# A change to a kernel

A Trainium2 kernel in raw Bass. Each change is traced through the code before it is run; then its result is given, and at the end why.

## The inputs

From the reference program:

~~~python
D_MODEL = 1024
BATCH = 1
SEQ = 2048
DEPTH = 1
EPS = 1e-6
HEAD_DIM = 64
GLA_HEADS = 4
GLA_DK = 48
GLA_DV = 96
GLA_WIDTH = GLA_HEADS * GLA_DV
GLA_GATE_RANK = 16
GLA_GATE_TEMP = 16.0
GLA_CHUNK = 64
LRU_WIDTH = 256
LRU_BLOCKS = 8
LRU_BLOCK = LRU_WIDTH // LRU_BLOCKS
LRU_C = 8.0
LRU_CONV = 4
SWA_HEADS = 6
SWA_WIDTH = SWA_HEADS * HEAD_DIM
DILATED_PATTERNS = ((128, 1), (512, 4), (2048, 16))
SWA_BLOCK = 128
ROPE_THETA = 500000.0
ROPE_DIM = HEAD_DIM // 4
MIX_WIDTH = GLA_WIDTH + LRU_WIDTH + SWA_WIDTH
FFN_DIM = 2816
FFN_CONV = 3
IN_SPLITS = (GLA_HEADS * GLA_DK, GLA_HEADS * GLA_DK, GLA_WIDTH, GLA_WIDTH, GLA_GATE_RANK,
             LRU_WIDTH, LRU_WIDTH, SWA_WIDTH, SWA_WIDTH, SWA_WIDTH)
IN_COLS = sum(IN_SPLITS)
kernel_name = 'hymba_style_gla_rglru_dilated_swa_trunk'
_drawn_inputs = setup_inputs
def setup_inputs(seed: int = 0) -> dict:
    key = jax.random.key(seed)
    ks = jax.random.split(key, 22)
    a0 = jax.random.uniform(ks[12], (DEPTH, LRU_WIDTH), jnp.float32, minval=0.9, maxval=0.999)
    a_base = a0 ** (1.0 / LRU_C)
    lru_lambda = jnp.log(a_base) - jnp.log1p(-a_base)
    return {
        'x': jax.random.normal(ks[0], (BATCH, SEQ, D_MODEL), jnp.float32),
        'norm_mix': _gain(ks[1], (DEPTH, D_MODEL)),
        'w_in': _normal(ks[2], (DEPTH, D_MODEL, IN_COLS), D_MODEL ** -0.5),
        'gla_w_gate': _normal(ks[3], (DEPTH, GLA_GATE_RANK, GLA_HEADS * GLA_DK), GLA_GATE_RANK ** -0.5),
        'gla_b_gate': _normal(ks[4], (DEPTH, GLA_HEADS * GLA_DK), 0.1),
        'gla_norm': _gain(ks[5], (DEPTH, GLA_DV)),
        'lru_conv_w': _normal(ks[6], (DEPTH, LRU_CONV, LRU_WIDTH), LRU_CONV ** -0.5),
        'lru_conv_b': _normal(ks[7], (DEPTH, LRU_WIDTH), 0.02),
        'lru_w_a': _normal(ks[8], (DEPTH, LRU_BLOCKS, LRU_BLOCK, LRU_BLOCK), LRU_BLOCK ** -0.5),
        'lru_b_a': _normal(ks[9], (DEPTH, LRU_WIDTH), 0.1),
        'lru_w_x': _normal(ks[10], (DEPTH, LRU_BLOCKS, LRU_BLOCK, LRU_BLOCK), LRU_BLOCK ** -0.5),
        'lru_b_x': _normal(ks[11], (DEPTH, LRU_WIDTH), 0.1),
        'lru_lambda': lru_lambda,
        'lru_norm': _gain(ks[13], (DEPTH, LRU_WIDTH)),
        'swa_norm': _gain(ks[14], (DEPTH, SWA_WIDTH)),
        'w_out': _normal(ks[15], (DEPTH, MIX_WIDTH, D_MODEL), MIX_WIDTH ** -0.5),
        'norm_ffn': _gain(ks[16], (DEPTH, D_MODEL)),
        'ffn_w_up': _normal(ks[17], (DEPTH, D_MODEL, 2 * FFN_DIM), D_MODEL ** -0.5),
        'ffn_conv_w': _normal(ks[18], (DEPTH, FFN_CONV, 2 * FFN_DIM), FFN_CONV ** -0.5),
        'ffn_conv_b': _normal(ks[19], (DEPTH, 2 * FFN_DIM), 0.02),
        'ffn_w_down': _normal(ks[20], (DEPTH, FFN_DIM, D_MODEL), FFN_DIM ** -0.5),
        'norm_final': _gain(ks[21], (D_MODEL,)),
    }
def setup_inputs(seed=0):
    import zlib
    import numpy as np
    out = dict(_drawn_inputs(seed))
    spreads = {}
    factors = {'gla_b_gate': 4.209, 'lru_b_a': 5.98, 'lru_b_x': 4.622, 'ffn_conv_b': 4.633}
    for name, (base, spread) in spreads.items():
        noise = np.random.default_rng([zlib.crc32(name.encode()), seed]).standard_normal(out[name].shape)
        drawn = base * np.exp(spread * noise) if base else spread * noise
        out[name] = __import__('jax').numpy.asarray(drawn.astype(out[name].dtype))
    for name, factor in factors.items():
        out[name] = (out[name] * factor).astype(out[name].dtype)
    return out
~~~

## The kernel

This version passes the check below. Parts that the changes do not touch are left out, as marked.

~~~python
from contextlib import ExitStack
import numpy as np
import concourse.bass as bass
from concourse import mybir
F32 = mybir.dt.float32
F32R = mybir.dt.float32r
BF16 = mybir.dt.bfloat16
ALU = mybir.AluOpType
ACT = mybir.ActivationFunctionType
AX = mybir.AxisListType
P = 128
D = 1024
KT = D // P
S = 2048
NB = 512
BLOCKS = S // NB
EPS = 1e-6
T_BI, T_BG, T_AQ, T_AK, T_AV, T_AR, T_CQ, T_CK, T_CV = 0, 2, 4, 6, 8, 11, 14, 17, 20
TILES = 23
# ... lines 20 to 24 left out
CH = 128
CHUNKS = S // CH
# ... lines 27 to 34 left out
PROJECTS = TILES * BLOCKS
FIRST = 2 * BLOCKS
LR_AT = [12 + 7 * b for b in range(BLOCKS)]
GL_AT = [45 + 11 * c // 4 for c in range(CHUNKS)]
GL_TURN_AT = [min(max(GL_AT[c] + 5, 54 + c), PROJECTS - 2) for c in range(CHUNKS)]
FRONT_ORIGIN = 165888
STAGED_AT = FRONT_ORIGIN - 12288
# ... lines 42 to 47 stand in the diff
ROTATE = [i ^ 8 if i < 16 else i for i in range(32)]
def free_semaphores(nc, used):
    nc.clear_and_free_semaphores(used)
# ... lines 51 to 59 left out
    return last
def three_passes(pe, out, w_hi, w_lo, x_hi, x_lo, first, last, resumed=False):
    pe.matmul(out, w_hi, x_hi, start=first, stop=False, skip_group_check=resumed)
# ... lines 63 to 69 stand in the diff
        def sb(name, shape, dt=F32):
            return ctx.enter_context(nc.sbuf_tensor(name, shape, dt))
        def sem(name):
            used.append(nc.alloc_semaphore(name))
            return used[-1]
        x_hi = sb("ip_x_hi", [P, KT, S], F32R)
        x_lo = sb("ip_x_lo", [P, KT, S], F32R)
        w_hi = sb("ip_w_hi", [P, 2, KT, P], F32R)
        w_lo = sb("ip_w_lo", [P, 2, KT, P], F32R)
        w_raw = sb("ip_w_raw", [P, KT, P])
        staged = nc.alloc_sbuf_tensor_at("ip_staged", [P, 2, NB], F32, offset=STAGED_AT)
        sb("ip_staged_place", [P, 2, NB])
        rstd = sb("ip_rstd", [P, S])
        MAP = 62464
        sb("front_map", [P, MAP // 4])
        def placed(name, shape, offset, dt=F32):
            return nc.alloc_sbuf_tensor_at(name, shape, dt, offset=FRONT_ORIGIN + offset)
# ... lines 87 to 92 left out
        w_second = nc.alloc_sbuf_tensor_at("ip_w_second", [P, KT, P], F32, offset=STAGED_AT)
# ... lines 94 to 106 left out
        v_tok = placed("gl_v_tok", [P, AW], 22528)
        k_tok = placed("gl_k_tok", [P, GP, P], 24064)
        scores = placed("gl_scores", [P, GH, CH], 25088)
# ... lines 110 to 116 stand in the diff
        ss = placed("gl_ss", [P, 4, GH], 32640)
        gl_rstd = placed("gl_rstd", [P, 4, GH], 32704)
        lr_x = placed("lr_x", [P, LT, LTAPS - 1 + NB], 32768)
# ... lines 120 to 130 left out
        o_all = placed("gl_o_all", [P, 4, AW], 32768)
        square = placed("gl_square", [P, AW], 38912)
        o_n = placed("gl_o_n", [P, AW], 40448)
# ... lines 134 to 140 stand in the diff
        x_loaded = [sem(f"ip_x_loaded{i}") for i in range(X_RING)]
        x_first_loaded = [sem(f"ip_x_first_loaded{i}") for i in range(3)]
# ... lines 143 to 150 left out
        w_loaded = sem("ip_w_loaded")
        w_second_loaded = sem("ip_w_second_loaded")
        w_hi_ready = sem("ip_w_hi_ready")
        w_ready = sem("ip_w_ready")
        product_done = sem("ip_product_done")
# ... lines 156 to 194 left out
        z_copied = sem("gl_z_copied")
# ... lines 196 to 207 left out
        tok_ready = sem("gl_tok_ready")
        scores_done = sem("gl_scores_done")
        scores_ready = sem("gl_scores_ready")
# ... lines 211 to 213 left out
        o_ready = sem("gl_o_ready")
# ... lines 215 to 226 left out
        def blk(b):
            return slice(b * NB, (b + 1) * NB)
# ... lines 229 to 242 left out
        def wait_landed(engine, n):
            engine.wait_ge(stored[n % 2], 16 * (n // 2 + 2))
# ... lines 245 to 247 left out
        def _(sp):
# ... lines 249 to 266 left out
            def store(n):
# ... lines 268 to 274 left out
                sp.dma_start(proj_t[t][:, blk(b)], staged[:, n % 2, :]).then_inc(stored[n % 2], 16)
# ... lines 276 to 287 left out
            def lr_load_x(b):
# ... lines 289 to 294 left out
                else:
                    sp.wait_ge(lr_zeroed, 1)
                    sp.dma_start(lr_x[:, :, LTAPS - 1:], proj_t[T_BI:T_BI + LT, :, blk(0)].rearrange("g p s -> p g s")).then_inc(lr_x_in, 16)
            def lr_load_gate(b):
# ... lines 299 to 301 left out
                sp.dma_start(gate[:, :, :], proj_t[T_BG:T_BG + LT, :, blk(b)].rearrange("g p s -> p g s")).then_inc(lr_gate_in, 16)
# ... lines 303 to 311 left out
            def gl_load_low(j):
# ... lines 313 to 316 left out
                sp.dma_start(low_rank[:, j % 2, :], proj_t[T_AQ, :, at]).then_inc(low_loaded[j % 2], 16)
            def gl_load_qkv(j):
# ... lines 319 to 323 left out
                for dst, t, tiles in ((q_in, T_AQ, GP), (k_in, T_AK, GP), (v_in, T_AV, 3)):
                    sp.dma_start(dst[:, j % 2, :, :], proj_t[t:t + tiles, :, at].rearrange("g p s -> p g s")).then_inc(qkv_loaded[j % 2], 16)
            def gl_load_r(j):
                at = slice(j * CH, (j + 1) * CH)
# ... lines 328 to 332 left out
                sp.dma_start(r_in[:, j % 2, :, :], proj_t[T_AR:T_AR + 3, :, at].rearrange("g p s -> p g s")).then_inc(r_loaded[j % 2], 16)
# ... lines 334 to 336 left out
            def load_first_of_attention():
                sp.wait_ge(roped, BLOCKS * (T_CV - T_CQ))
                sp.wait_ge(lr_stored, 16 * BLOCKS)
                wait_landed(sp, BLOCKS * (T_CV - 1))
                sp.dma_start(idb[:, :], ident_bf).then_inc(first_in, 16)
# ... lines 342 to 347 stand in the diff
            sp.wait_ge(x_first_loaded[1], 16)
            load_weights(1)
# ... lines 350 to 354 left out
            for n in range(PROJECTS):
                for j in range(CHUNKS):
# ... lines 357 to 360 left out
                if n % 4 == 2 and 6 <= n and n // 4 + 2 < TILES:
# ... lines 362 to 373 left out
                for j in range(CHUNKS):
                    if n == GL_TURN_AT[j] + 1:
                        gl_store(j)
                    if n == GL_TURN_AT[j]:
# ... lines 378 to 383 stand in the diff
                    store(n - 1)
                if not is_rope(n):
                    store(n)
            sp.wait_ge(lr_stored, 16 * BLOCKS)
            for p in range(2):
                sp.wait_ge(gl_stored[p], 16 * CHUNKS // 2)
        @block.gpsimd
        def _(pool):
# ... lines 392 to 402 left out
            def square_outputs(j):
                pool.wait_ge(o_ready, j + 1)
# ... lines 405 to 418 left out
        def _(act):
            def weights_high(t, p, multiplied):
                if t == 1:
                    act.wait_ge(w_second_loaded, 16)
                else:
                    act.wait_ge(w_loaded, 16 * max(t, 1))
                if multiplied is not None:
                    act.wait_ge(product_done, multiplied)
# ... lines 427 to 527 left out
            def gl_tokens(j):
# ... lines 529 to 533 left out
                act.activation(k_tok[:, :, :], k_bank[:, 0:GP * P].rearrange("p (m k) -> p m k", m=GP), ACT.Copy).then_inc(tok_ready, 1)
            def gl_output(j):
# ... lines 536 to 543 left out
                ins.then_inc(o_ready, 1)
# ... lines 545 to 570 left out
            for n in range(FIRST, PROJECTS + 1):
# ... lines 572 to 596 left out
                        lr_std(b)
                for j in range(CHUNKS):
                    if n == GL_AT[j] - 3:
# ... lines 600 to 605 stand in the diff
            dve.memset(ones[:, :], 1.0).then_inc(consts_ready, 1)
            dve.memset(eps[:, :], EPS).then_inc(consts_ready, 1)
            def weights_low(t, p):
                dve.wait_ge(w_hi_ready, t + 1)
                dve.tensor_tensor(w_lo[:, p, :, :], raw_of(t)[:, :, :], w_hi[:, p, :, :].bitcast(F32),
                                  ALU.subtract).then_inc(w_ready, 1)
# ... lines 612 to 632 left out
            def drain(n):
                dve.wait_ge(product_done, n + 1)
                dve.wait_ge(stored[n % 2], 16 * (n // 2 + 1))
                at, bank, scale = staged[:, n % 2, :], banks[bank_of(n)][:, :], rstd[:, blk(place(n)[1])]
                if T_CQ <= place(n)[0] < T_CK:
                    dve.scalar_tensor_tensor(out=at, in0=bank, scalar=HD ** -0.5, in1=scale, op0=ALU.mult, op1=ALU.mult).then_inc(bank_free, 1)
                else:
                    dve.tensor_tensor(at, bank, scale, ALU.mult).then_inc(bank_free, 1)
# ... lines 641 to 809 left out
            for n in range(FIRST, PROJECTS + 1):
# ... lines 811 to 843 left out
                if n < PROJECTS:
                    drain(n)
                if n in GL_AT:
# ... lines 847 to 852 stand in the diff
            def begin(n):
                t, b = place(n)
                if n < FIRST:
                    if b == 0:
                        pe.wait_ge(w_ready, t + 1)
# ... lines 858 to 860 left out
                else:
                    if b == 0:
                        pe.wait_ge(w_ready, t + 1)
# ... lines 864 to 868 left out
            def project(n, first, last):
# ... lines 870 to 875 left out
                if last == KT:
                    ins.then_inc(product_done, 1)
            def sum_squares(b):
# ... lines 879 to 881 left out
                pe.matmul(banks[SUM_BANK[b]][:, :], ones[:, :], total[:, b % 2, :], start=True, stop=True).then_inc(sum_done, 1)
# ... lines 883 to 900 left out
            def gl_gate(j, turns):
# ... lines 902 to 905 left out
                else:
                    pe.wait_ge(z_copied, j)
                if turns:
                    pe.wait_ge(tok_ready, turns)
# ... lines 910 to 912 left out
            def gl_turn(j, gates):
                pe.wait_ge(factors_ready, j + 1)
                pe.wait_ge(z_copied, gates)
                if j:
                    pe.wait_ge(tok_ready, j)
# ... lines 918 to 935 left out
            def gl_update(j):
                pe.wait_ge(tok_ready, j + 1)
# ... lines 938 to 946 left out
            def gl_output(j, m):
                if m == 0:
                    pe.wait_ge(scores_ready, j + 1)
# ... lines 950 to 968 left out
            for n in range(PROJECTS):
# ... lines 970 to 992 left out
                    turns += 1
                    gl_inner(GL_AT.index(n))
# ... lines 995 to 1000 stand in the diff
SPAN = 128
TILES_0 = S // SPAN
DOUBLE = 8
FIRST_1 = TILES_0 + DOUBLE
TURNS = FIRST_1 + TILES_0
OW = HD + 1
ROW = HEADS * (OW + 1)
NEG = HEADS * OW
CW = HEADS * HD
# ... lines 1010 to 1012 left out
def attention_blocks():
# ... lines 1014 to 1017 left out
            yield 2, r, b
    for b in range(S // (DILATIONS[1] * SPAN)):
# ... lines 1020 to 1026 stand in the diff
        def sb(name, shape, dt=F32):
            return ctx.enter_context(nc.sbuf_tensor("at_" + name, shape, dt))
        def sem(name):
# ... lines 1030 to 1036 stand in the diff
        k_s = sb("k_s", [P, 2, GROUPS, 2 * SPAN])
# ... lines 1038 to 1044 stand in the diff
        inverse = sb("inverse", [P, HEADS, 1])
        o_f = sb("o_f", [P, 2, CW])
        squares = sb("squares", [P, CW])
        ss = sb("ss", [P, 2, 1])
        out = sb("out", [P, 2, GROUPS, NB])
        w_sums = sb("w_sums", [P, W_RING, 4, OC * P])
# ... lines 1051 to 1073 stand in the diff
        pt_odd = sem("pt_odd")
        vt_done = sem("vt_done")
        v_ready = sem("v_ready")
# ... lines 1077 to 1087 left out
        stored = [sem(f"stored{i}") for i in range(4)]
# ... lines 1089 to 1100 left out
        def blk(b):
            return slice(b * NB, (b + 1) * NB)
# ... lines 1103 to 1164 left out
        def _(sp):
            def load_one(b, a, t, landed):
                sp.dma_start(qkv[:, a, :, blk(b)], proj_t[t:t + GROUPS, :, blk(b)].rearrange("g p s -> p g s")).then_inc(landed[b], 16)
            def store_sums(i):
# ... lines 1169 to 1173 left out
                sp.dma_start(rows_of(o_scratch[0 if i < TILES_0 else 1], i), place_of(i)).then_inc(stored[i % 4], 16)
            def store_values(b):
                sp.wait_ge(v_ready, b + 1)
                sp.dma_start(v_scratch[b * SPAN:(b + 1) * SPAN, :], v_tok[:, v_slot(b), :, :].rearrange("p h d -> p (h d)")).then_inc(v_stored, 16)
# ... lines 1178 to 1188 left out
            def load_rows(j):
                m = j - TILES_0
                if j < FIRST_1:
                    for p in range(4):
                        sp.wait_ge(stored[p], stores_below(TILES_0, p))
                else:
                    needed = TILES_0 + 2 * (blocks[j][1] + 1)
                    for p in range(4):
                        sp.wait_ge(stored[p], stores_below(needed, p))
                if m >= R_RING:
                    sp.wait_ge(joined, m - R_RING + 1)
                sp.dma_start(rows[:, m % R_RING, 0:parts(j), :], rows_of(o_scratch[0 if j < FIRST_1 else 1], j)).then_inc(rows_in[m % R_RING], 16)
# ... lines 1201 to 1206 stand in the diff
            def store_weights(i):
                sp.wait_ge(w_summed, 4 * (i + 1))
                sp.dma_start(s_t[i], w_sums[:, i % W_RING, :, :]).then_inc(w_stored[i % W_RING], 16)
            def load_first_of_projection():
                for i in range(W_RING):
                    sp.wait_ge(w_stored[i], 16 * len(range(i, KP, W_RING)))
                sp.dma_start(w_raw[:, 0, :, 0:P], w_slabs[0, :, :, 0:P]).then_inc(w_first_loaded, 16)
                for k in range(4):
                    sp.dma_start(mix_in[:, k, :], mix_t[k, :, blk(0)]).then_inc(mix_loaded[k], 16)
                sp.dma_start(w_raw[:, 0, :, P:2 * P], w_slabs[0, :, :, P:2 * P]).then_inc(w_loaded[0], 16)
                sp.dma_start(mix_fifth[:, :], mix_t[4, :, blk(0)]).then_inc(mix_loaded[4], 16)
                sp.dma_start(w_raw[:, 1, :, :], w_slabs[1]).then_inc(w_loaded[1], 16)
# ... lines 1219 to 1228 stand in the diff
                load_one(b, 1, T_CK, qk_in)
                if b:
                    load_one(b, 2, T_CV, values_in)
            for j in range(TURNS):
# ... lines 1233 to 1259 left out
            for p in range(4):
                sp.wait_ge(stored[p], stores_below(FIRST_1, p))
        @block.gpsimd
        def _(pool):
            def stage(j):
                if j >= TILES_0 + 2:
                    pool.wait_ge(scores_ready, GROUPS * (j - 1))
# ... lines 1267 to 1269 left out
                if double(j):
                    for c in range(2):
                        pool.tensor_copy(k_s[:, j % 2, :, c * SPAN:(c + 1) * SPAN], tokens(1, j)[:, :, c, :]).then_inc(staged, 1)
                else:
                    pool.tensor_copy(k_s[:, j % 2, :, 0:SPAN], tokens_before(1, j)).then_inc(staged, 1)
                    pool.tensor_copy(k_s[:, j % 2, :, SPAN:2 * SPAN], tokens(1, j)).then_inc(staged, 1)
                    pool.tensor_copy(q_s[:, j % 2, :, 0:SPAN], tokens(0, j)).then_inc(staged, 1)
# ... lines 1277 to 1320 left out
        def _(act):
            def exps(j, g):
                act.wait_ge(max_ready, GROUPS * j + (g + 1))
                if j:
                    act.wait_ge(pt_done, GROUPS * j + (g - 2))
# ... lines 1326 to 1333 left out
            def turned_odd(i):
                act.wait_ge(pt_done, GROUPS * i + 2)
# ... lines 1336 to 1338 left out
            def take_values(b):
                act.wait_ge(vt_done, b + 1)
# ... lines 1341 to 1345 left out
                act.activation(v_tok[:, v_slot(b), :, 0:HD], v_bank[:, 0:CW].rearrange("p (h d) -> p h d", h=HEADS), ACT.Copy).then_inc(v_ready, 1)
            def stage_queries(j):
# ... lines 1348 to 1350 left out
                if j >= TILES_0 + 2:
                    act.wait_ge(scores_ready, GROUPS * (j - 1))
# ... lines 1353 to 1357 left out
            def norm(i):
# ... lines 1359 to 1364 left out
                act.activation(ss[:, i % 2, :], ss[:, i % 2, :], ACT.Ln, bias=eps[:, :], scale=1.0 / CW).then_inc(ln_ready, 1)
                act.wait_ge(ln_ready, f + 1)
# ... lines 1367 to 1373 stand in the diff
                    exps(j, 0)
                if j < FIRST_1:
                    exps(j, 1)
                if 0 <= j - 1 < TURNS:
                    turned_odd(j - 1)
                if FIRST_1 <= j < TURNS:
                    exps(j, 1)
                if j < TURNS:
                    exps(j, 2)
                if TILES_0 <= j - 1 < TURNS:
# ... lines 1384 to 1388 left out
                if j == TURNS + 1:
                    for k in range(4):
                        act.wait_ge(mix_loaded[k], 16)
                        act.activation(mix_even_hi[:, k, :], mix_in[:, k, :], ACT.Copy).then_inc(even_hi_ready, 1)
                if FIRST_1 <= j - 2 < TURNS:
                    norm(j - 2)
                if j == TURNS - 1:
                    act.wait_ge(w_first_loaded, 16)
                    act.activation(w_first[:, 0, :, :], w_raw[:, 0, :, 0:P], ACT.Copy).then_inc(first_hi_ready, 1)
        @block.vector
        def _(dve):
            dve.memset(eps[:, :], EPS).then_inc(cleared, 1)
            def maxima(j, g):
                dve.wait_ge(scores_ready, GROUPS * j + (g + 1))
# ... lines 1403 to 1407 left out
                if double(j):
                    dve.tensor_reduce(neg[:, j % 2, :, 2 * g:2 * g + 2].rearrange("p c h -> p h c"), at.rearrange("p h (c k) -> p h c k", c=2),
                                      AX.X, ALU.max, negate=True).then_inc(max_ready, 1)
                elif j < FIRST_1:
                    dve.tensor_reduce(neg[:, j % 2, 0, 2 * g:2 * g + 2], at[:, :, 0:width(j)], AX.X, ALU.max, negate=True).then_inc(max_ready, 1)
                else:
                    dve.wait_ge(probs_ready, GROUPS * (j - 1) + g + 1)
# ... lines 1415 to 1418 left out
                    ins.then_inc(max_ready, 1)
            def turned_even(i, g):
                dve.wait_ge(pt_done, GROUPS * i + (g + 1))
# ... lines 1422 to 1424 left out
            def find_low(i):
                m, n = i - TILES_0, parts(i)
                dve.wait_ge(rows_in[m % R_RING], 16 * (m // R_RING + 1))
                dve.wait_ge(max_ready, GROUPS * (i + 1))
                for p in (i % 2, i % 2 + 2):
                    dve.wait_ge(stored[p], stores_below(min(i, FIRST_1), p))
# ... lines 1431 to 1434 left out
            def take_sums(i):
                dve.wait_ge(o_done, i + 1)
                if i < TILES_0:
                    if i >= 4:
                        dve.wait_ge(stored[i % 4], 16 * (i // 4))
                    dve.tensor_copy(sums_at(i), o_pair[:, 0:1, 0:NEG]).then_inc(o_taken, 1)
                    dve.wait_ge(max_ready, GROUPS * (i + 1))
                    dve.tensor_copy(place_of(i)[:, 0, NEG:ROW], neg[:, i % 2, 0, :]).then_inc(neg_saved, 1)
                else:
# ... lines 1444 to 1446 left out
                    else:
                        for p in (i % 2, i % 2 + 2):
                            dve.wait_ge(stored[p], stores_below(min(i, FIRST_1), p))
                    dve.tensor_tensor(per_head(sums_at(i)), per_head(o_pair[:, 0:parts(i), 0:NEG]), weight_of(i, 0), ALU.mult).then_inc(o_taken, 1)
            def take_outputs(i):
# ... lines 1452 to 1456 left out
                if r == 0 and b >= 2:
                    dve.wait_ge(out_stored[b % 2], 16 * (b // 2))
                dve.tensor_tensor(out[:, b % 2, :, r::4], v_bank[:, 0:CW].rearrange("p (g i) -> p g i", g=GROUPS),
                                  gain[:, :].unsqueeze(2).to_broadcast([P, GROUPS, SPAN]), ALU.mult).then_inc(out_ready, 1)
            def normalise(i):
# ... lines 1462 to 1466 left out
                dve.reciprocal(inverse[:, :, :], total[:, :, HD:OW]).then_inc(inverted, 1)
# ... lines 1468 to 1470 left out
                dve.tensor_tensor(o_f[:, i % 2, :].rearrange("p (h d) -> p h d", d=HD), total[:, :, 0:HD],
                                  inverse[:, :, :].to_broadcast([P, HEADS, HD]), ALU.mult).then_inc(o_f_ready, 1)
            def first_low():
                dve.wait_ge(first_hi_ready, 1)
                dve.tensor_tensor(w_first[:, 1, :, :], w_raw[:, 0, :, 0:P], w_first[:, 0, :, :].bitcast(F32), ALU.subtract)
            def even_low(k):
                dve.wait_ge(even_hi_ready, k + 1)
                if k == 0:
# ... lines 1479 to 1485 stand in the diff
                if j < TURNS:
                    maxima(j, 1)
                if FIRST_1 <= j - 2 < TURNS:
                    normalise(j - 2)
                if 0 <= j - 1 < TURNS:
# ... lines 1491 to 1493 left out
                if j < TURNS:
                    maxima(j, 2)
                if TILES_0 <= j - 1 < TURNS:
                    find_low(j - 1)
                if j == TURNS:
                    first_low()
                    take_outputs(j - 3)
                if 0 <= j - 1 < TURNS:
                    take_sums(j - 1)
            take_outputs(TURNS - 2)
            normalise(TURNS - 1)
            for k in range(3):
                even_low(k)
            take_outputs(TURNS - 1)
# ... lines 1508 to 1523 stand in the diff
                if g == 0:
                    if pat == 0:
# ... lines 1526 to 1533 left out
                if GROUPS * j + g >= GROUPS * FIRST_1 + 2:
                    pe.wait_ge(max_ready, GROUPS * j + g - 1)
                elif GROUPS * j + g >= 2:
                    pe.wait_ge(probs_ready, GROUPS * j + g - 1)
                at = mask[:, 2 if double(j) else 1 if b else 0, :]
# ... lines 1539 to 1543 left out
                for c in range(parts(j)):
                    for hh in range(2):
                        heads = slice(HD * hh, HD * (hh + 1))
# ... lines 1547 to 1553 left out
                ins.then_inc(scores_ready, 1)
            def turn_probs(i, g):
                pe.wait_ge(probs_ready, GROUPS * i + (g + 1))
# ... lines 1557 to 1563 left out
            def sums(i, g):
# ... lines 1565 to 1574 left out
                for hh in range(2):
                    h = 2 * g + hh
                    for half in range(1 if first(i) else 2):
                        to = o_pair[:, half if double(i) else 0, h * OW:(h + 1) * OW]
                        at = slice((2 * hh + half) * SPAN, (2 * hh + half + 1) * SPAN)
                        ins = pe.matmul(to, probs_t[:, g, at], v_tok[:, v_half(i, half), h, :], start=half == 0 or double(i),
                                        stop=half == 1 or double(i) or first(i))
                if g == GROUPS - 1:
                    ins.then_inc(o_done, 1)
            def turn_outputs(i):
# ... lines 1585 to 1589 left out
                    pe.wait_ge(o_taken, FIRST_1)
                for g in range(GROUPS):
                    ins = pe.transpose(v_bank[:, g * SPAN:(g + 1) * SPAN], o_f[:, i % 2, g * SPAN:(g + 1) * SPAN], idf[:, :])
# ... lines 1593 to 1604 stand in the diff
                    turn_probs(j - 1, 2)
                if now:
# ... lines 1607 to 1613 stand in the diff
                if last:
                    sums(j - 1, 2)
def shape_constants():
    def bf16_bits(v):
        return (np.ascontiguousarray(v).view(np.uint32) >> 16).astype(np.uint16)
    rot = HD // 4
# ... lines 1620 to 1623 left out
    for head in range(2):
        lo = slice(head * HD, head * HD + rot // 2)
        hi = slice(head * HD + rot // 2, head * HD + rot)
        rope[lo, 0] = rope[hi, 0] = np.cos(angle)
        rope[lo, 1], rope[hi, 1] = -np.sin(angle), np.sin(angle)
    q = np.arange(SPAN)[:, None]
    k = np.arange(SPAN)[None, :]
    masks = np.full((P, 3, 2 * SPAN), -1e30, np.float32)
# ... lines 1632 to 1635 left out
    ident = np.eye(P, dtype=np.float32)
# ... lines 1637 to 1643 left out
HB = HALF // NB
# ... lines 1645 to 1653 left out
def output_projection(nc, block, used, mix_t, x_t, w_slabs, norm_gain, rstd, x2_t, h_t, origin, w_loaded, mix_loaded, out_stored,
                      w_raw, mix_in, w_first, mix_fifth, mix_even,
                      x2_stored, h_in, slab_in, slabs, h_raw, h_lo, h_hi, slab, slab_sums, slot, squares, total):
    with ExitStack() as ctx:
        def sb(name, shape, dt=F32):
            return ctx.enter_context(nc.sbuf_tensor("op_" + name, shape, dt))
        def sem(name):
            used.append(nc.alloc_semaphore("op_" + name))
            return used[-1]
        sb("map", [P, 217600 // 4])
        def placed(name, shape, offset, dt=F32):
            return nc.alloc_sbuf_tensor_at("op_" + name, shape, dt, offset=origin + offset)
# ... lines 1666 to 1676 left out
        banks = [ctx.enter_context(nc.psum_tensor(f"op_bank{i}", [P, NB], F32)) for i in range(4)]
# ... lines 1678 to 1682 left out
        w_ready = sem("w_ready")
# ... lines 1684 to 1686 left out
        product_done = sem("product_done")
# ... lines 1688 to 1701 left out
        def blk(b):
            return slice(b * NB, (b + 1) * NB)
# ... lines 1704 to 1978 left out
def conv_ffn(nc, block, used, op_product_done, op_added, op_first_low_ready, op_slab_summed, op_summed, op_square_ready, x2_t, h_t, slabs, w_down, conv, gains, rstd, a_t, s_t, t_t, out_t, origin, x2_stored, h_in, slab_in,
             b_raw, b_lo, b_hi_first, raw, s12, ring_first, op_squares, op_total):
    with ExitStack() as ctx:
        def sb(name, shape, dt=F32):
            return ctx.enter_context(nc.sbuf_tensor("ff_" + name, shape, dt))
        def sem(name):
            used.append(nc.alloc_semaphore("ff_" + name))
            return used[-1]
# ... lines 1987 to 1992 left out
        def placed(name, shape, offset, dt=F32):
            return nc.alloc_sbuf_tensor_at("ff_" + name, shape, dt, offset=origin + offset)
# ... lines 1995 to 2016 left out
        banks = [ctx.enter_context(nc.psum_tensor(f"ff_bank{i}", [P, NB], F32)) for i in range(8)]
        out_rstd = rstd[:, 0:HALF]
        total = rstd[:, HALF:S]
        consts_in = sem("consts_in")
# ... lines 2021 to 2034 left out
        product_done = sem("product_done")
# ... lines 2036 to 2064 left out
        out_stored = [sem(f"out_stored{b}") for b in range(HB)]
        X, Y, Z, SUM = (0, 5), (1, 6), (2, 7), (4, 3)
# ... lines 2067 to 2109 left out
        def blk(b):
            return slice(b * NB, (b + 1) * NB)
# ... lines 2112 to 2675 left out
        def _(pe):
            def multiply(half, m):
# ... lines 2678 to 2680 left out
                o, bank, first = {"A00": (B00, X, True), "S1": (T1, Y, True), "S2": (T2, X, False), "A01": (B10, Z, True),
# ... lines 2682 to 2726 left out
            def sum_squares(half, b):
                pe.wait_ge(drained, OC * GROUPS_OF_DRAINS * half + OC * (5 - b) + SUM[b] % OC + 1)
                pe.wait_ge(totalled, 4 * OC * half + OC * (4 - b))
                pe.matmul(banks[SUM[b]][:, :], ones[:, :], total[:, blk(b)], start=True, stop=True).then_inc(sum_done, 1)
            for half in range(HALVES):
                for m in range(USES):
# ... lines 2733 to 2737 left out
                    if half == 0 and m == 0:
# ... lines 2739 to 2743 left out
                        pe.matmul(banks[3][:, :], ones[:, :], op_squares[:, 1, :], start=False, stop=True).then_inc(op_sum_done, 1)
# ... lines 2745 to 2750 left out
            bank = banks[SUM[0]][:, :]
# ... lines 2752 to 2754 left out
            for i in range(OC):
                pe.wait_ge(square_ready, 7 * OC + i + 1)
                pe.matmul(bank, ones[:, :], squares[:, i % 2, :], start=False, stop=i == OC - 1).then_inc(tail_summed, 1)
# ... lines 2758 to 2761 left out
def program(nc, t, out_t):
    proj_t = nc.dram_tensor("proj_t", [TILES, P, S], F32, kind="Internal").ap()
# ... lines 2764 to 2772 left out
    def ffn_placed(name, shape, offset, dt=F32):
        return nc.alloc_sbuf_tensor_at("ff_" + name, shape, dt, offset=FFN_ORIGIN + offset)
# ... lines 2775 to 2779 left out
    def sem(name):
        across.append(nc.alloc_semaphore(name))
        return across[-1]
# ... lines 2783 to 2788 stand in the diff
    w_first_loaded = sem("op_w_first_loaded")
    mix_loaded = [sem(f"op_mix_loaded{i}") for i in range(5)]
    out_stored = [sem(f"at_out_stored{i}") for i in range(2)]
# ... lines 2792 to 2794 left out
    def placed(name, shape, offset, dt=F32):
        return nc.alloc_sbuf_tensor_at("op_" + name, shape, dt, offset=FFN_ORIGIN + offset)
    op_places = [placed("w_raw", [P, 2, KT, 2 * P], OP_W_RAW), placed("mix_in", [P, 4, NB], OP_MIX_IN),
                 placed("w_first", [P, 2, KT, P], 143872, F32R), placed("mix_fifth", [P, NB], 152064),
# ... lines 2799 to 2809 stand in the diff
        rstd = ctx.enter_context(nc.sbuf_tensor("ffn_rstd", [P, S], F32))
        block = ctx.enter_context(nc.Block())
        taken_over = output_projection(nc, block, across, mix_t, t["x_t"], t["w_out"], t["gains"][:, 0, :], rstd, x2_t, h_t, FFN_ORIGIN, w_loaded, mix_loaded, out_stored,
# ... lines 2813 to 2864 left out
~~~

## The check

Each version is built for the chip and then run in the instruction-level simulator with its race detector on. The run must end, and the outputs must be finite and agree with the reference within bounds. A version can fail by a data race, a semaphore race, a deadlock, NaN or inf, wrong values, a read of memory that it has not written, or a refusal by the build. The simulator fills memory that was never written with NaN and refuses most reads of bytes that still belong to an earlier tile. The race detector takes semaphore waits and drains, with what follows from them, as order. Queue order serves between TensorE's matmuls and transposes, except in the row-tile case below; on another engine it does not order a compute instruction's write after an earlier compute instruction's read, whatever the distance. It also counts as data races, when nothing orders them, two engines on one PSUM bank and 32-partition quadrant, reads included; two matmuls from different row tiles of one tiling mode into one bank and quadrant; and two Pool instructions in which different Q7 cores both read or both write the same 16 partitions, the cores being counted from each operand's start partition. A wait on an engine's compute instruction covers its earlier compute instructions. Most reads of SBUF or PSUM bytes last written under another tensor's name are refused, padding included.

## Change 1, to the kernel above

~~~diff
--- before.py
+++ after.py
@@ -42,6 +42,9 @@
 X_RING = 3
 QK_FIRST = FRONT_ORIGIN + 45088
 ATTENTION_CONSTS = FRONT_ORIGIN + 61056
+IDENT_AT = ATTENTION_CONSTS + 1792
+NEG_AT = ATTENTION_CONSTS + 2304
+V_FIRST_AT = 145408
 MASKED = 188416
 LARGEST = float(np.finfo(np.float32).max)
 HD = 64
@@ -63,7 +66,7 @@
     pe.matmul(out, w_hi, x_lo, start=False, stop=False, skip_group_check=resumed)
     return pe.matmul(out, w_lo, x_hi, start=False, stop=last, skip_group_check=resumed)
 def mixer_front(nc, x_t, norm_gain, w_tiles, rope, proj_t, gate_w, gate_b, causal, ident, gla_gain, lr_consts, lr_gate_w, mix_t,
-                stored, first_in, qk_first, idb, ident_bf, mask, masks):
+                stored, first_in, qk_first, idb, ident_bf, mask, masks, idf, v_first, v_first_in, neg, pairs, first_scores_ready, first_max_ready):
     with ExitStack() as ctx:
         used = []
         ctx.callback(free_semaphores, nc, used)
@@ -110,7 +113,6 @@
         state = placed("gl_state", [P, 2, GP, 2, DV], 27136)
         w_gate = placed("gl_w_gate", [P, GP, P], 31232)
         keep = placed("gl_keep", [P, 2, CH], 30208, mybir.dt.uint32)
-        idf = placed("gl_idf", [P, P], 60192)
         b_gate = placed("gl_b_gate", [P, GP], 32544)
         gl_gain = placed("gl_gain", [P, 3], 32576)
         e_end = placed("gl_e_end", [P, 2, GP], 32608)
@@ -134,7 +136,9 @@
         r_in = placed("gl_r_in", [P, 2, 3, CH], 41984)
         tables = placed("rp_tables", [P, 2, 2, NB], 45088)
         turned_pair = placed("rp_turned_pair", [P, 2, NB], 53280)
-        banks = [ctx.enter_context(nc.psum_tensor(f"ip_bank{i}", [P, NB], F32)) for i in range(8)]
+        singles = [ctx.enter_context(nc.psum_tensor(f"ip_bank{i}", [P, NB], F32)) for i in range(4)]
+        banks = singles[0:2] + [pairs[1][:, 0:NB], pairs[1][:, NB:], pairs[0][:, 0:NB], pairs[0][:, NB:]] + singles[2:4]
+        first_scores = [pair[:, :].rearrange("p (h k) -> p h k", h=2)[:, :, 0:SPAN] for pair in pairs]
         v_bank, k_bank, st_bank, turn_bank = banks[2], banks[3], banks[6], banks[7]
         s_bank = banks[4:6]
         gain_in = sem("ip_gain_in")
@@ -342,6 +346,11 @@
                 sp.dma_start(mask[:, :, :], masks).then_inc(first_in, 16)
                 for a, t in ((0, T_CQ), (1, T_CK)):
                     sp.dma_start(qk_first[:, a, :, :], proj_t[t:t + GROUPS, :, blk(0)].rearrange("g p s -> p g s")).then_inc(first_in, 16)
+            def load_first_values():
+                wait_landed(sp, BLOCKS * (T_CV + 2))
+                sp.wait_ge(product_done, BLOCKS * (TILES - 1))
+                sp.wait_ge(w_ready, TILES)
+                sp.dma_start(v_first[:, :, :], proj_t[T_CV:T_CV + GROUPS, :, blk(0)].rearrange("g p s -> p g s")).then_inc(v_first_in, 16)
             sp.dma_start(gain[:, :], norm_gain).then_inc(gain_in, 16)
             load_weights(0)
             load_x(0)
@@ -378,6 +387,8 @@
                         gl_load_r(j)
                 if n == BLOCKS * T_CV + 4:
                     load_first_of_attention()
+                if n == PROJECTS - 2:
+                    load_first_values()
                 if is_rope(n + 1):
                     load_tables(n + 1)
                 if is_rope(n - 1):
@@ -600,6 +611,7 @@
                         gl_exps(j)
                     if n == GL_AT[j] + 3:
                         gl_std(j)
+            act.preload_act_table_set("natural_log_exp_and_others")
         @block.vector
         def _(dve):
             dve.sem_inc(bank_free, 8)
@@ -847,6 +859,8 @@
                     gl_mask(GL_AT.index(n))
                 if is_rope(n):
                     turn_pairs(n)
+            dve.wait_ge(first_scores_ready, 1)
+            dve.tensor_reduce(neg[:, 0, 0, 0:2], first_scores[0], AX.X, ALU.max, negate=True).then_inc(first_max_ready, 1)
         @block.tensor
         def _(pe):
             pe.wait_ge(consts_ready, 2)
@@ -995,6 +1009,17 @@
                 if n + 4 in GL_AT:
                     gl_gate(GL_AT.index(n + 4), turns)
                     gates += 1
+            pe.wait_ge(first_in, 64)
+            pe.wait_ge(o_ready, CHUNKS)
+            pe.wait_ge(tok_ready, CHUNKS)
+            pe.wait_ge(z_copied, CHUNKS)
+            for g in range(2):
+                for hh in range(2):
+                    pe.matmul(first_scores[g][:, hh, :], idb[:, :], mask[:, 0, 0:SPAN], start=True, stop=False)
+                for hh in range(2):
+                    heads = slice(HD * hh, HD * (hh + 1))
+                    ins = pe.matmul(first_scores[g][:, hh, :], qk_first[heads, 0, g, 0:SPAN], qk_first[heads, 1, g, 0:SPAN], start=False, stop=True)
+                ins.then_inc(first_scores_ready, 1)
 HEADS = 6
 GROUPS = HEADS // 2
 DILATIONS = (1, 4, 16)
@@ -1020,7 +1045,7 @@
         for r in range(DILATIONS[1]):
             yield 1, r, b
 def dilated_attention(nc, proj_t, ident, swa_gain, v_scratch, o_scratch, mix_t, w_down, s_t,
-                      proj_stored, first_in, qk_first, idb, mask, w_slabs, w_loaded, w_first_loaded, mix_loaded, out_stored, w_raw, mix_in, w_first, mix_fifth, mix_even_hi, mix_even_lo):
+                      proj_stored, first_in, qk_first, idb, mask, idf, v_first, v_first_in, neg, pairs, scores_ready, max_ready, w_slabs, w_loaded, w_first_loaded, mix_loaded, out_stored, w_raw, mix_in, w_first, mix_fifth, mix_even_hi, mix_even_lo):
     with ExitStack() as ctx:
         used = []
         ctx.callback(free_semaphores, nc, used)
@@ -1030,7 +1055,7 @@
             used.append(nc.alloc_semaphore("at_" + name))
             return used[-1]
         qkv = sb("qkv", [P, 3, GROUPS, S])
-        idf = sb("idf", [P, P])
+        sb("idf_place", [P, P])
         gain = sb("gain", [P, GROUPS])
         eps = sb("eps", [P, 1])
         q_s = sb("q_s", [P, 2, GROUPS, 2 * SPAN])
@@ -1038,7 +1063,7 @@
         v_tok = sb("v_tok", [P, V_RING, HEADS, OW])
         probs = sb("probs", [P, GROUPS, 4 * SPAN])
         probs_t = sb("probs_t", [P, GROUPS, 4 * SPAN])
-        neg = sb("neg", [P, 2, 2, HEADS])
+        sb("neg_place", [P, 2, 2, HEADS])
         o_sb = sb("o_sb", [P, 2, 2, ROW])
         rows = sb("rows", [P, R_RING, 2, ROW])
         weight = sb("weight", [P, 2, 2, 2, HEADS])
@@ -1051,23 +1076,20 @@
         masked = nc.alloc_sbuf_tensor_at("at_masked", [P, GROUPS, 2, 2 * SPAN], F32, offset=MASKED)
         def bank(name, n=1):
             return ctx.enter_context(nc.psum_tensor("at_" + name, [P, n * NB], F32))
-        s_pair = [bank(f"s{i}", 2)[:, :].rearrange("p (h k) -> p h k", h=2) for i in range(2)]
+        s_pair = [pair[:, :].rearrange("p (h k) -> p h k", h=2) for pair in pairs]
         t_bank = [bank(f"t{i}") for i in range(2)]
         o_pair = bank("o", 2)[:, :].rearrange("p (c k) -> p c k", c=2)
         o_bank, v_bank = o_pair[:, 0, :], o_pair[:, 1, :]
-        consts_in = sem("consts_in")
         gain_in = sem("gain_in")
         ones_set = sem("ones_set")
         w_in = [sem(f"w_in{i}") for i in range(W_RING)]
         w_summed = sem("w_summed")
         w_stored = [sem(f"w_stored{i}") for i in range(W_RING)]
         qk_in = [sem(f"qk_in{b}") for b in range(BLOCKS)]
-        values_in = [sem(f"values_in{b}") for b in range(BLOCKS)]
+        values_in = [v_first_in] + [sem(f"values_in{b}") for b in range(1, BLOCKS)]
         cleared = sem("cleared")
         q_staged = sem("q_staged")
         staged = sem("staged")
-        scores_ready = sem("scores_ready")
-        max_ready = sem("max_ready")
         probs_ready = sem("probs_ready")
         pt_done = sem("pt_done")
         pt_even = sem("pt_even")
@@ -1201,6 +1223,8 @@
             def load_weights(i):
                 if i >= W_RING:
                     sp.wait_ge(w_stored[i % W_RING], 16 * (i // W_RING))
+                if i == 0:
+                    sp.wait_ge(vt_done, 4)
                 for m in range(2):
                     sp.dma_start(w_sums[:, i % W_RING, 2 * m:2 * m + 2, :], w_down[m, 2 * i:2 * i + 2].rearrange("k p c -> p k c")
                                  ).then_inc(w_in[i % W_RING], 16)
@@ -1219,10 +1243,8 @@
             def store_out(b):
                 sp.wait_ge(out_ready, 4 * (b + 1))
                 sp.dma_start(mix_t[5:8, :, blk(b)].rearrange("g p s -> p g s"), out[:, b % 2, :, :]).then_inc(out_stored[b % 2], 16)
-            sp.dma_start(idf[:, :], ident).then_inc(consts_in, 16)
             for p in range(2):
                 sp.wait_ge(proj_stored[p], 16 + 16 * PROJECTS // 2)
-            load_one(0, 2, T_CV, values_in)
             sp.dma_start(gain[:, :], swa_gain).then_inc(gain_in, 16)
             for b in range(BLOCKS):
                 load_one(b, 0, T_CQ, qk_in)
@@ -1367,7 +1389,6 @@
                 act.activation(ss[:, i % 2, :], ss[:, i % 2, :], ACT.Exp, scale=-0.5).then_inc(rstd_ready, 1)
                 act.wait_ge(rstd_ready, f + 1)
                 act.activation(o_f[:, i % 2, :], o_f[:, i % 2, :], ACT.Copy, scale=ss[:, i % 2, :]).then_inc(scaled, 1)
-            act.preload_act_table_set("natural_log_exp_and_others")
             act.wait_ge(cleared, 1)
             for j in range(TURNS + 5):
                 if j < TURNS:
@@ -1479,7 +1500,7 @@
                     dve.wait_ge(probs_ready, GROUPS * TURNS)
                 dve.tensor_tensor(mix_even_lo[:, k, :], mix_in[:, k, :], mix_even_hi[:, k, :].bitcast(F32), ALU.subtract)
             for j in range(TURNS + 1):
-                if j < TURNS:
+                if 0 < j < TURNS:
                     maxima(j, 0)
                 if 0 <= j - 1 < TURNS:
                     turned_even(j - 1, 0)
@@ -1508,16 +1529,14 @@
             even_low(3)
         @block.tensor
         def _(pe):
-            pe.wait_ge(first_in, 64)
             def turn_values(b):
                 if b % 4 == 0:
                     pe.wait_ge(values_in[b // 4], 16)
-                if b == 0:
-                    pe.wait_ge(consts_in, 16)
                 if b:
                     pe.wait_ge(v_ready, b)
+                at = v_first if b < 4 else qkv[:, 2, :, :]
                 for g in range(GROUPS):
-                    ins = pe.transpose(v_bank[:, g * SPAN:(g + 1) * SPAN], qkv[:, 2, g, b * SPAN:(b + 1) * SPAN], idf[:, :])
+                    ins = pe.transpose(v_bank[:, g * SPAN:(g + 1) * SPAN], at[:, g, b * SPAN:(b + 1) * SPAN], idf[:, :])
                 ins.then_inc(vt_done, 1)
             def scores(j, g):
                 pat, r, b = blocks[j]
@@ -1593,12 +1612,14 @@
                 ins.then_inc(turned_out, 1)
             for j in range(TURNS + 4):
                 now, last = j < TURNS, 0 <= j - 1 < TURNS
-                if now:
+                if now and j:
                     scores(j, 0)
                 if last:
                     turn_probs(j - 1, 0)
-                if now:
+                if now and j:
                     scores(j, 1)
+                if j == 0:
+                    turn_values(j)
                 if last:
                     turn_probs(j - 1, 1)
                     sums(j - 1, 0)
@@ -1607,7 +1628,7 @@
                     scores(j, 2)
                 if last:
                     sums(j - 1, 1)
-                if j < TILES_0:
+                if 0 < j < TILES_0:
                     turn_values(j)
                 if FIRST_1 <= j - 3 < TURNS:
                     turn_outputs(j - 3)
@@ -2783,6 +2804,13 @@
     proj_stored = [sem(f"ip_stored{i}") for i in range(2)]
     first_in = sem("at_first_in")
     qk_first = nc.alloc_sbuf_tensor_at("at_qk_first", [P, 2, GROUPS, NB], F32, offset=QK_FIRST)
+    v_first = nc.alloc_sbuf_tensor_at("at_v_first", [P, GROUPS, NB], F32, offset=V_FIRST_AT)
+    v_first_in = sem("at_v_first_in")
+    pairs = []
+    neg = nc.alloc_sbuf_tensor_at("at_neg", [P, 2, 2, HEADS], F32, offset=NEG_AT)
+    scores_ready, max_ready = sem("at_scores_ready"), sem("at_max_ready")
+    idf = nc.alloc_sbuf_tensor_at("gl_idf", [P, P], F32, offset=IDENT_AT)
+    handed_over = [idf, v_first, v_first_in, neg, pairs, scores_ready, max_ready]
     idb = nc.alloc_sbuf_tensor_at("at_idb", [P, P], BF16, offset=ATTENTION_CONSTS)
     mask = nc.alloc_sbuf_tensor_at("at_mask", [P, 3, 2 * SPAN], BF16, offset=ATTENTION_CONSTS + 256)
     w_loaded = [sem(f"op_w_loaded{i}") for i in range(2)]
@@ -2799,11 +2827,12 @@
                  [placed(f"mix_even_{name}", [P, KT, NB], OP_MIX_EVEN + 16384 * i, F32R) for i, name in enumerate(("hi", "lo"))]]
     with ExitStack() as ctx:
         ctx.enter_context(nc.sbuf_tensor("pad_to_1k", [P, 224], F32))
+        pairs += [ctx.enter_context(nc.psum_tensor(f"at_s{i}", [P, 2 * NB], F32)) for i in range(2)]
         mixer_front(nc, t["x_t"], t["norm_mix"], t["w_in"], t["rope"], proj_t, t["gla_w_gate"], t["gla_b_gate"], t["causal"], t["ident"],
                     t["gla_norm"], t["lru"], t["lru_w"], mix_t,
-                    proj_stored, first_in, qk_first, idb, t["ident_bf"].bitcast(BF16), mask, t["masks"].bitcast(BF16))
+                    proj_stored, first_in, qk_first, idb, t["ident_bf"].bitcast(BF16), mask, t["masks"].bitcast(BF16), *handed_over)
         dilated_attention(nc, proj_t, t["ident"], t["swa_norm"], v_scratch, o_scratch, mix_t, t["w_down"], s_t,
-                          proj_stored, first_in, qk_first, idb, mask,
+                          proj_stored, first_in, qk_first, idb, mask, *handed_over,
                           t["w_out"], w_loaded, w_first_loaded, mix_loaded, out_stored, *op_places[0:4], *op_places[4])
     with ExitStack() as ctx:
         ctx.callback(free_semaphores, nc, across)
~~~

### Trace

1. The diff, in order.
   - Constants: IDENT_AT, NEG_AT and V_FIRST_AT.
   - mixer_front takes seven more arguments.
   - `idf` leaves map offset 60192.
   - The front's eight banks become four singles plus the halves of two outer pairs.
   - SP gains `load_first_values`, called at n = 90.
   - The ACT table preload moves to the front's end.
   - DVE's front tail does the g=0 maximum of turn 0. PE's front tail does scores g=0 and g=1.
   - Attention takes idf, neg, the pairs, scores_ready and max_ready from outside, with place holders in the stack.
   - values_in[0] becomes v_first_in. `load_weights(0)` waits for vt_done 4. SP drops the idf load and the block-0 value load.
   - DVE skips maxima(0,0). PE skips scores(0,0) and scores(0,1), drops the first_in and consts_in waits, and moves turn_values(0) earlier.
   - program allocates all of these.

2. Do the high addresses fit? ATTENTION_CONSTS = 165888 + 61056 = 226944. idb takes 256 B and mask 3·256·2 = 1536 B, up to 228736. idf follows with 512 B to 229248, and neg with 2·2·6·4 = 96 B to 229344. The SBUF page gives 224 KiB = 229376 per partition, so 32 B remain. The front map ends at 165888 + 62464 = 228352, below both. The earlier constants already ended at 228736.

3. Where does v_first fall? `staged` is at 153600, and staged plus rstd (4096 + 8192) ends at FRONT_ORIGIN, so w_raw ends at 153600 if the stack is contiguous. Counting back: w_raw 149504–153600, w_lo 141312–149504, with w_lo slot 1 at 145408. v_first is 3·512·4 = 6144 B, 145408–151552: w_lo slot 1 and the first 2048 B of w_raw.

4. Can that DMA overwrite live weights? Slot 1 holds odd tiles, the last being 21, whose products are n = 84..87. `product_done` at 4·22 = 88 covers n = 87. Tile 22 uses slot 0. w_raw's last load is tile 22; ACT reads it, then DVE's `weights_low` waits `w_hi_ready` and increments `w_ready`. `w_ready` at 23 therefore follows both reads. No tile 23 exists. Closed.

5. Has its source landed? Value tiles 20, 21 and 22 of block 0 are n = 80, 84 and 88, all even. `wait_landed(sp, 88)` is stored[0] ≥ 16·46 = 736, that is 16 initial plus 45 stores, n = 0, 2, ..., 88. Each reuse of a staging slot waits for the preceding store, so counts cannot be borrowed. SP issues store(88) at iteration 88, before this call at 90. No wait points forward.

6. Are the banks sound? The pairs take four banks and the singles four; attention takes 2·2 + 2 + 2 = 8. The front's indices 4, 5 (s_bank) are pair 0, and 2, 3 (v_bank, k_bank) are pair 1. Both phases use the same tensor names for the pairs, so no read of the pairs crosses a name.

7. Could PE's tail overwrite a bank still being read? It waits for `o_ready` 16, `tok_ready` 16 and `z_copied` 16. Scores reads are also behind `scores_ready`, which gl_output waits on. gl_turn and gl_gate guard their bank reuse by tok_ready and z_copied, so the final counts give the same protection. The lines mapping z and o to banks, and bank_of, are left out; the visible counters match one increment per chunk. GL_AT[15] = 45 + 41 = 86, and ACT's loop reaches 92.

8. Are the new matmuls legal? Each half of a pair is 512 fp32, one bank, so hh=0 and hh=1 go to different banks. In each bank the mask product with `start=True` comes first, then one 64-row product with `start=False`. The two row tiles of that mode, partitions 0–63 and 64–127, never meet in one bank. The mask product uses the full array, another tiling mode. `first_in` 64 counts idb, mask and two qk loads, 4·16. All operands are then loaded under their own names.

9. Does the DVE tail collide? It waits for first_scores_ready 1 and reads pair 0, while PE writes g=1 in pair 1. Output `neg[:, 0, 0, 0:2]` is [P,2] from [P,2,128], the form of maxima for a first tile. DVE's wait comes after all its front work, so nothing PE needs is queued behind it.

10. Do the shared counts continue? scores_ready leaves the front at 2; scores(0,2) makes 3. max_ready leaves at 1; maxima(0,1) waits for scores_ready 2 and makes 2, and maxima(0,2) makes 3. exps(0,0) wants 1. scores(0,2) wants probs_ready 1 before rewriting pair 0. scores(1,0), index 3, wants 2. These semaphores belong to `across`, so the front's clearing leaves them alone. Only PE raises one, and only DVE the other.

11. Which waits left with the removed lines? PE's first_in wait is now in PE's own front tail. The idf load is the front's, already used by GLA transposes. values_in[0] is met by one DMA of 16. Blocks 1–3 keep their own loads through `if b:`. `at = v_first if b < 4` covers tokens 0..511; b = 4 reads qkv from column 512.

12. turn_values(0) no longer follows all of SP's proj_stored waits, and its v_bank lies on the front's turn_bank. Is that ordered? The front clears and frees its semaphores on leaving its context, and attention follows that exit. The line creating the front's Block is left out, so the boundary's exact ordering is not printed. The old PE code likewise started scores after only first_in on banks the front had just drained, so the phase boundary must supply order; otherwise those scores raced too.

13. Can attention write over v_first early? The stack with base 2048 puts qkv at 2048–75776, and v_tok, probs and o_sb below the region for moderate rings. V_RING and R_RING are left out, so w_sums' start cannot be totalled. `load_weights(0)` waits for vt_done 4, and later slots queue behind that wait on SP; rows and out are filled only from turn 16 on.

14. Can that wait lock? turn_values(0..3) need v_ready from ACT and turns 0..3; take_sums waits on stores only from i = 4. The q/k loads are issued before SP's turn loop. So vt_done reaches 4 without later SP work.

15. Does the op map reach idf or neg during late prefetch? With ffn_rstd on a base of 1152 (2048 − 896), the origin is 9344, and 9344 + 217600 = 226944, exactly below the attention constants. The preload only moves to an earlier point on the same engine.

16. No fault was found. The riskiest access is the v_first DMA over w_lo slot 1 and w_raw, closed by `sp.wait_ge(product_done, BLOCKS * (TILES - 1))` with `sp.wait_ge(w_ready, TILES)`. The remaining doubt is the left-out bank readers and the phase boundary. The forecast is a pass.

Verdict before the run: it passes the check (chance of passing: 77 in 100).

### Result

The version passed the check.

## Why change 1 passed

A near version failed with a data race:

~~~text
RaceCondition: Single-core race (core 0)
WRITE(op_w_raw_63) without proper synchronization with prior op READ(at_neg_59) which is Activation instruction #837, but this WRITE is only synchronized with Activation instructions through #832. The current op is SDMA packets on HWDGE queue of SP (qSPDynamicHW) engines 0,1,2,3,4,5,6,7,8,9,10,11,12,13,14,15 (#408 on engine 0).
Prior Instruction I-8288 : ACT Activation wait:S[at_pt_done]>=112 out=[dt.float32@at_probs_set:[[1536, 128], [1, 256]]] in=[dt.float32@at_masked_6648_set:[[1536, 128], [1, 256]], dt.float32@at_neg_59_set:[[24, 128], [1, 1]], -1, 0] func=ActivationFunctionType.Exp 
[cut]
~~~

From that version to this one:

~~~diff
--- before.py
+++ after.py
@@ -44,5 +44,5 @@
 ATTENTION_CONSTS = FRONT_ORIGIN + 61056
 IDENT_AT = ATTENTION_CONSTS + 1792
-NEG_AT = FRONT_ORIGIN + 60736
+NEG_AT = ATTENTION_CONSTS + 2304
 V_FIRST_AT = 145408
 MASKED = 188416
~~~

The easiest place to break is the address of `neg`. It is now allocated outside the attention stack and is read as the bias of the exponentials until attention's last turns, while SP already fetches the output projection's first weights.

In the near version `NEG_AT = FRONT_ORIGIN + 60736` is 226624, so `neg` takes 226624 to 226720. The message reports the DMA write of `op_w_raw` unordered with an ACT read of `at_neg`. Its `wait:S[at_pt_done]>=112` fits `GROUPS * j + (g - 2)` at j = 38, g = 0, one of the last of 40 turns. `load_first_of_projection` waits for `w_stored`, which does not cover that read; the checker finds ACT ordered only through #832, and the read is #837.

`NEG_AT = ATTENTION_CONSTS + 2304` puts `neg` at 229248 to 229344. That is after idb, mask and idf, and 32 bytes below the 229376 active bytes that the SBUF page gives. With the origin inferred as 9344, the map `[P, 217600 // 4]` ends at 226944: the near address lay inside it, this one above it. `OP_W_RAW` and `FFN_ORIGIN` are not printed, but the message itself shows the overlap.

The rule comes from the message: an early write needs order with the last read of the bytes, or other bytes.

On a chip. No chip run of this version is shown, and a pass in the simulator leaves that open.

The trace in hindsight. Steps 2 and 15 decided it: `neg` ends 32 bytes under the limit, and the op map ends at 226944, below it. Step 16 named the `v_first` DMA as the riskiest access; the near run shows that the placement of `neg` against the early `op_w_raw` load was at least as delicate. 

Step 7 (banks of the left-out readers), step 12 (the phase boundary, argued from the older code) and step 13 (`V_RING`, `R_RING`) rested on left-out lines, and step 15 on an inferred origin. The pass shows that the simulator finds no race or stale read at these places; it does not show which left-out line orders them.

To carry over. When a buffer moves to a fixed address outside its phase's stack, compare its byte range with every region that the next phase prefetches into before the buffer's last read, as well as with the end of the partition.
